# A change to a kernel

A Trainium2 kernel in raw Bass. Each change is traced through the code before it is run; then its result is given, and at the end why.

## The inputs

From the reference program:

~~~python
D_MODEL = 1024
BATCH = 1
SEQ = 256
DEPTH = 2
DEC_BATCH = 1
DEC_SEQ = 64
PAST_LEN = 256
CHUNK = 64
D_PLE = 256
N_ATT = (DEPTH + 1) // 2
N_REC = DEPTH // 2
HEAD_DIM = 64
FOX_HEADS = 8
Q_BLOCK = 128
SWA_HEADS = 8
SWA_KV_HEADS = 2
SWA_GROUP = SWA_HEADS // SWA_KV_HEADS
WINDOW = 128
WINDOW_CHUNKS = WINDOW // CHUNK
ML_HEADS = 4
ML_QK = 128
ML_V = 256
D_FF = 4096
CONV_W = 3
EPS = 1e-6
NEG = -1e30
ATT_SIZES = (FOX_HEADS * HEAD_DIM, FOX_HEADS * HEAD_DIM, FOX_HEADS * HEAD_DIM, FOX_HEADS, SWA_HEADS * HEAD_DIM, SWA_KV_HEADS * HEAD_DIM, SWA_KV_HEADS * HEAD_DIM)
REC_SIZES = (ML_HEADS * ML_QK, ML_HEADS * ML_QK, ML_HEADS * ML_V, ML_HEADS, ML_HEADS, ML_HEADS * ML_V)
ATT_IN = 3 * FOX_HEADS * HEAD_DIM + FOX_HEADS + SWA_HEADS * HEAD_DIM + 2 * SWA_KV_HEADS * HEAD_DIM
REC_IN = 2 * ML_HEADS * ML_QK + 2 * ML_HEADS * ML_V + 2 * ML_HEADS
ATT_OUT = (FOX_HEADS + SWA_HEADS) * HEAD_DIM
REC_OUT = ML_HEADS * ML_V
~~~

The reference program's inputs, by name, type and shape:

~~~text
x_prompt: float32 [1, 256, 1024]
x_sample: float32 [1, 64, 1024]
p_prompt: float32 [2, 1, 256, 256]
p_sample: float32 [2, 1, 64, 256]
cache_fox_k: float32 [1, 1, 256, 8, 64]
cache_fox_v: float32 [1, 1, 256, 8, 64]
cache_fox_logf: float32 [1, 1, 256, 8]
cache_swa_k: float32 [1, 1, 128, 2, 64]
cache_swa_v: float32 [1, 1, 128, 2, 64]
state_mlstm_c: float32 [1, 1, 4, 128, 256]
state_mlstm_n: float32 [1, 1, 4, 128]
state_mlstm_m: float32 [1, 1, 4]
state_ffn_conv: float32 [2, 1, 2, 4096]
ln_mix_pre: float32 [2, 1024]
ln_mix_post: float32 [2, 1024]
ln_ffn_pre: float32 [2, 1024]
ln_ffn_post: float32 [2, 1024]
w_att_in: float32 [1, 1024, 2312]
fox_fb: float32 [1, 8]
swa_sink: float32 [1, 8]
w_att_out: float32 [1, 1024, 1024]
w_rec_in: float32 [1, 1024, 3080]
rec_ig_b: float32 [1, 4]
rec_fg_b: float32 [1, 4]
rec_norm: float32 [1, 1024]
w_rec_out: float32 [1, 1024, 1024]
w_ffn_up: float32 [2, 1024, 8192]
ffn_conv_w: float32 [2, 3, 4096]
ffn_conv_b: float32 [2, 4096]
w_ffn_down: float32 [2, 4096, 1024]
w_ple: float32 [2, 256, 1024]
w_ple_gate: float32 [2, 1024, 1024]
~~~

## The kernel

This version passes the check below. Parts that the changes do not touch are left out, as marked.

~~~python
from contextlib import ExitStack
import concourse.bass as bass
from concourse import mybir
ACT = mybir.ActivationFunctionType
ALU = mybir.AluOpType
F32 = mybir.dt.float32
F32R = mybir.dt.float32r
X = mybir.AxisListType.X
P = 128
D = 1024
KT = D // P
TP, TS = 256, 64
T = TP + TS
# ... lines 14 to 25 left out
             + [("og", 2), ("og", 3), ("v", 6), ("v", 7)] + [("og", j) for j in range(4, 8)])
REC_COLS = [{"q": 0, "k": 512, "v": 1024, "og": 2056}[kind] + P * j for kind, j in REC_UNITS]
REC_AT = {unit: i for i, unit in enumerate(REC_UNITS)}
UNITS, at = {}, 0
for l, n_in in ((0, len(ATT_COLS)), (1, len(REC_COLS))):
    for name, n in ((f"in{l}", n_in), (f"out{l}", 8), (f"up{l}", 2 * FT), (f"down{l}", FT), (f"ple{l}", 2), (f"gate{l}", 8)):
        UNITS[name] = at
        at += n
# ... lines 34 to 40 stand in the diff
         ("S", 0), ("pe", 2), ("pe", 3), ("vt", 0), ("norm", 0), ("u", 6), ("narrow", 0), ("cache", 0), ("cache", 1),
         ("PT", 0), ("S", 1), ("par", 2), ("par", 3), ("u", 7), ("norm", 1), ("PV", 0), ("cache", 2), ("cache", 3), ("o", 0), ("u", 8),
         ("PT", 1), ("S", 2), ("lf", 0), ("u", 9), ("norm", 2), ("PV", 1), ("vt", 1), ("o", 1), ("u", 10)]
    for s in range(2, 6):
        e += [("PT", s), ("S", s + 1)]
        e += [("u", 2 * s + 7), ("norm", s + 1)] if s < 5 else [("norm", s + 1), ("u", 2 * s + 7)]
        e += [("PV", s)] + ([("vt", s - 1)] if s > 2 else [])
        e += [("o", s)] + ([("u", 2 * s + 8)] if s < 5 else [])
# ... lines 49 to 61 left out
def group_order():
    o = [("x", 0), ("x", 1), ("par", 1)] + [("x", j) for j in range(2, KT)] + [("in0", i) for i in range(4)]
# ... lines 64 to 91 left out
        o += [(f"out{l}", i) for i in range(2, 8)]
        o += [("Cp", h) for h in range(MH)] if l else [("kt", i) for i in range(5)]
        o += [(f"up{l}", i) for i in range(2 * FT)]
        o += [(f"down{l}", 0), (f"cs{l}", 0)] + [(f"down{l}", i) for i in range(1, 8)] + [(f"ple{l}", i) for i in range(8)]
        o += [(f"gate{l}", i) for i in range(8 if l == 0 else 7)]
    return o + [("y", 0), ("y", 1), ("y", 2), ("gate1", 7), ("y", 3), ("y", 4), ("y", 5), ("y_end", 0)]
GROUPS = {key: n for n, key in enumerate(group_order())}
assert len(GROUPS) == len(group_order())
# ... lines 100 to 105 stand in the diff
        b = fixed.get(key)
        if b is None:
            k = int(key[0] in upper)
            b = 4 * k + turn[k] % 4
            turn[k] += 1
        banks.append(b)
        previous.append(last.get(b))
# ... lines 113 to 117 left out
VECTOR_TILES = [j for j in range(KT) if j not in POOL_TILES]
def eights(stage, j):
    return 8 * (NORMS[stage] // 2) + j + 1
def encoder_step(nc, I, O):
    ctx = ExitStack()
    with ctx:
        def sb(name, shape, dt=F32):
            return ctx.enter_context(nc.sbuf_tensor(name, shape, dt))
        made = {}
        def sem(name):
            if name not in made:
                made[name] = ctx.enter_context(nc.semaphore(name))
            return made[name]
# ... lines 131 to 148 left out
        xtok = scratch("xtok", [P, 3, D])
# ... lines 150 to 153 left out
        wnr = scratch("wnr", [P, 2, KT, 8])
# ... lines 155 to 190 left out
        FrowR = scratch("FrowR", [104, TP + PAST + TS], F32R)
# ... lines 192 to 202 left out
        wide = scratch("wide", [P, KT, 100], F32R)
# ... lines 204 to 207 left out
        sdec = scratch("sdec", [P, MH, TS])
# ... lines 209 to 211 left out
        xT = sb("xT", [P, KT, T])
        hH = sb("hH", [P, KT, T], F32R)
        hL = sb("hL", [P, KT, T], F32R)
        mix = sb("mix", [P, KT, T])
        sqb = sb("sqb", [P, KT, T])
# ... lines 217 to 227 left out
        Frow = cv[:].rearrange("p s t -> p (s t)")[0:8, 0:TP + PAST + TS]
# ... lines 229 to 237 left out
        wnH = sb("wnH", [P, 2, KT, 8], F32R)
        wnL = sb("wnL", [P, 2, KT, 8], F32R)
        ident = sb("ident", [P, P])
        ones = sb("ones", [P, P])
# ... lines 242 to 250 left out
        bank = [ctx.enter_context(nc.psum_tensor(f"bank{i}", [P, 512], F32)) for i in range(8)]
# ... lines 252 to 254 left out
        def gid(name, i=0):
            return GROUPS[name, i]
        def gbank(g):
            return bank[BANKS[g]]
        def done(g):
            return bank_done[BANKS[g]]
        READ = {}
        def read_by(name, signal, n, earlier=0):
            for i in range(n):
                READ[gid(name, i)] = (signal, earlier + i + 1)
        for n, i in enumerate((1, 0, 2, 3)):
# ... lines 266 to 272 stand in the diff
                                ("vtok", "vtok_read", 8), ("Y", "Yn", 12), ("Cs", "C_new", MH), ("Cp", "Cp", MH), ("heads", "mo_f", 8)):
            read_by(name, signal, n)
        for i in range(6):
            READ[gid("y", i)] = ("ytok", i + 1)
        for l in range(2):
            for name, signal, n in (("cs", "csT", 1), ("ple", "ple_sb", 8), ("gate", "sigm", 8), ("out", "mixed", 8), ("down", "ffn_mixed", 8)):
                read_by(f"{name}{l}", signal, n, l * n)
            for i in range(2 * FT):
                READ[gid(f"up{l}", i)] = (("us" if i % 2 else "gp") + str(l), i // 2 + 1)
# ... lines 282 to 293 left out
        for gi in range(len(GROUPS)):
# ... lines 295 to 297 left out
        def bank_free(eng, g):
            if PREVIOUS[g] is not None:
                name, value = READ[PREVIOUS[g]]
                eng.wait_ge(sem(name), value)
        def bank_full(eng, g, it=0):
            signal, value = FULL[g]
            eng.wait_ge(signal, value + it)
        def y_columns(half):
            return slice(0, 512) if half == 0 else slice(512, 896)
# ... lines 307 to 309 left out
        def add_squares(eng, ops, stage):
            for j in range(1, KT - 1):
                k = (KT - 2) * NORMS[stage] + j
                eng.wait_ge(sem("sq"), 8 * NORMS[stage] + j + 1)
                if j > 1:
                    eng.wait_ge(sem("sq_added"), k - 1)
                ops.tensor_tensor(sqb[:, 0, :], sqb[:, 0, :], sqb[:, j, :], ALU.add).then_inc(sem("sq_added"), 1)
        def pieces(s):
            n = T if s > 3 else P + TS
            return [(4, 0, 0, P), (4, P, P, TP), (5, 0, 384, P), (5, P, 384 + P, TP), (6, 0, 768, n)]
# ... lines 320 to 328 stand in the diff
                if u >= R:
                    sp.wait_ge(lo_ready, u - R + 1)
                dst = raw[:, u % R, :].rearrange("p (k c) -> p k c", k=src.shape[1])
# ... lines 332 to 339 stand in the diff
                with sp.Fori(0, FT // 2) as it:
                    for s in range(4):
                        u = u0 + s
                        sp.wait_ge(lo_ready, it * 4 + (u - R + 1))
                        c = it * (2 * P) + (s // 2) * P + (s % 2) * FF
                        src = I["w_ffn_up"][l][:, bass.ds(c, P)].rearrange("(k p) c -> p k c", p=P)
                        dst = raw[:, u % R, :].rearrange("p (k c) -> p k c", k=KT)
                        sp.dma_start(dst, src).then_inc(raw_landed[u % R], 16)
                u0 = UNITS[f"down{l}"]
                with sp.Fori(0, KT) as it:
                    for s in range(4):
                        u = u0 + s
                        sp.wait_ge(lo_ready, it * 4 + (u - R + 1))
                        src = I["w_ffn_down"][l][s * D:(s + 1) * D, bass.ds(it * P, P)].rearrange("(k p) c -> p k c", p=P)
                        dst = raw[:, u % R, :].rearrange("p (k c) -> p k c", k=KT)
                        sp.dma_start(dst, src).then_inc(raw_landed[u % R], 16)
                for i in range(2):
                    load(UNITS[f"ple{l}"] + i, I["w_ple"][l][:, i * 512:(i + 1) * 512].rearrange("(k p) c -> p k c", p=P))
                for i in range(8):
                    load(UNITS[f"gate{l}"] + i, col_unit(I["w_ple_gate"][l], i * P))
            for half in range(2):
                c = y_columns(half)
                for t in range(3):
                    sp.wait_ge(sem("ytok"), 3 * half + t + 1)
                    dst = O["y_prompt"][0, t * P:t * P + P] if t < 2 else O["y_sample"][0]
                    sp.dma_start(dst[:, c], xtok[0:TOK[t][1], t, c]).then_inc(sem("y_stored"), 16)
            sp.wait_ge(sem("y_end"), 1)
            sp.dma_start(O["y_prompt"][0, :, 896:D].rearrange("(t p) c -> p t c", p=P), xtok[:, 0:2, 896:D]).then_inc(sem("y_stored"), 16)
            sp.wait_ge(sem("y_end"), 2)
            sp.dma_start(O["y_sample"][0, :, 896:D], xtok[0:TS, 2, 896:D]).then_inc(sem("y_stored"), 16)
            sp.wait_ge(sem("y_stored"), 16 * 8)
        @block.gpsimd
        def _(pool):
# ... lines 373 to 379 left out
            link(g.memset(ident[:], 0.0))
            link(g.affine_select(out=ident[:], in_=ident[:], compare_op=ALU.not_equal, fill=1.0, base=0,
# ... lines 382 to 385 left out
            g.memset(ones[:], 1.0).then_inc(sem("const"), 1)
# ... lines 387 to 399 left out
            link(g.tensor_copy(MS[0:64, TP:T], MFox[0:64, 256:320]))
            link(g.tensor_copy(MS[64:128, TP:T], MFox[64:128, 320:384]))
# ... lines 402 to 410 left out
            pool.dma_start(kcs[:], I["cache_swa_k"][0, 0].rearrange("p h d -> p (h d)")).then_inc(ld_band, 16)
            pool.dma_start(vcs[:], I["cache_swa_v"][0, 0].rearrange("p h d -> p (h d)")).then_inc(ld_band, 16)
            pool.dma_start(sinkb[:], I["swa_sink"][0:1, :].to_broadcast([P, NH])).then_inc(ld_band, 16)
            for l in range(2):
                pool.dma_start(petok[:, l, 0:2, :], I["p_prompt"][l, 0].rearrange("(t p) d -> p t d", p=P)).then_inc(ld_pe, 16)
                pool.dma_start(petok[0:TS, l, 2, :], I["p_sample"][l, 0]).then_inc(ld_pe, 16)
            for i, nm in enumerate(("w_att_in", "w_rec_in")):
                c = (1536, 2048)[i]
                pool.dma_start(wnr[:, i], I[nm][0][:, c:c + 8].rearrange("(k p) c -> p k c", p=P)).then_inc(sem("ld_narrow"), 16)
            pool.dma_start(prow[0:96, 0, :], I["ffn_conv_w"][0].rearrange("t (j c) -> (t j) c", c=P)).then_inc(par0, 16)
            pool.dma_start(prow[96:128, 0, :], I["ffn_conv_b"][0].rearrange("(j c) -> j c", c=P)).then_inc(par0, 16)
            inverse_rms("mixpre0")
            pool.dma_start(kcache[:], I["cache_fox_k"][0, 0].rearrange("(t p) h d -> p t (h d)", p=P)).then_inc(ld_cache, 16)
            pool.dma_start(bcol[:, 0:1], I["fox_fb"].rearrange("a h -> h a"), allow_slow_non_contiguous=True).then_inc(sem("ld_bias"), 16)
            pool.dma_start(bcol[0:4, 1:2], I["rec_ig_b"].rearrange("a h -> h a"), allow_slow_non_contiguous=True).then_inc(sem("ld_bias"), 16)
            pool.dma_start(bcol[0:4, 2:3], I["rec_fg_b"].rearrange("a h -> h a"), allow_slow_non_contiguous=True).then_inc(sem("ld_bias"), 16)
            pool.dma_start(bcol[0:4, 3:4], I["state_mlstm_m"][0].rearrange("a h -> h a"), allow_slow_non_contiguous=True).then_inc(sem("ld_bias"), 16)
            pool.dma_start(prow[0:96, 1, :], I["ffn_conv_w"][1].rearrange("t (j c) -> (t j) c", c=P)).then_inc(par, 16)
            pool.dma_start(prow[96:128, 1, :], I["ffn_conv_b"][1].rearrange("(j c) -> j c", c=P)).then_inc(par, 16)
            pool.dma_start(nrow[0:64, 1, :], I["state_ffn_conv"][1, 0].rearrange("r (j c) -> (r j) c", c=P)).then_inc(par, 16)
            for i, nm in enumerate(("ln_mix_pre", "ln_mix_post", "ln_ffn_pre", "ln_ffn_post")):
                pool.dma_start(nrow[64 + 8 * i:72 + 8 * i, 1, :], I[nm][1].rearrange("(j c) -> j c", c=P)).then_inc(par, 16)
            pool.dma_start(nrow[96:104, 1, :], I["rec_norm"][0].rearrange("(j c) -> j c", c=P)).then_inc(par, 16)
            pool.dma_start(vcache[:], I["cache_fox_v"][0, 0].rearrange("(t p) h d -> p t (h d)", p=P)).then_inc(ld_cache, 16)
            pool.dma_start(clf[:], I["cache_fox_logf"][0, 0].rearrange("(t p) h -> p t h", p=P)).then_inc(ld_cache, 16)
# ... lines 436 to 440 left out
            def post_pool(stage):
                inverse_rms(stage)
                pool.wait_ge(sem("rms_copied"), NORMS[stage] // 2 + 1)
                for i, j in enumerate(POOL_TILES):
# ... lines 445 to 447 left out
                    g.tensor_tensor(xT[:, j, :], xT[:, j, :], mix[:, j, :], ALU.add).then_inc(sem("x_pool"), 1)
            for l in range(2):
                if l == 0:
                    def spread_queries(s):
                        pool.wait_ge(sem("in_read0"), 3 + s if s < 4 else 7 + 3 * (s - 4))
                        tile = 4 + s if s < 4 else s - 4
                        g.tensor_copy(QB[0:64, s, 0:64], mix[0:64, tile, TP:T]).then_inc(sem("queries"), 1)
                        g.tensor_copy(QB[64:128, s, 64:128], mix[64:128, tile, TP:T]).then_inc(sem("queries"), 1)
                    pool.wait_ge(sem("in_read0"), 1)
                    for group in range(2):
                        for half in range(2):
                            g.tensor_copy(kdup[64 * half:64 * half + 64, group, :], kplain[64 * group:64 * group + 64, :]).then_inc(sem("keys_doubled"), 1)
# ... lines 460 to 466 left out
                    store(O["s_fox_logf"][0, 0], lftok[0:TS, 2, :])
# ... lines 468 to 471 left out
                    store(O["s_fox_v"][0, 0].rearrange("p h d -> p (h d)"), Vtok[0:TS, 2, :])
                    store(O["p_swa_v"][0, 0].rearrange("p h d -> p (h d)"), Stok[:, 1, P:2 * P])
                    store(O["s_swa_v"][0, 0, 64:128].rearrange("p h d -> p (h d)"), Stok[0:TS, 2, P:2 * P])
                else:
                    signal, value = FULL[gid("down0", 7)]
                    pool.wait_ge(signal, value)
                    g.memset(wide[:].bitcast(F32), 0.0)
                    g.memset(selM[:].bitcast(F32), 0.0).then_inc(sem("M_zero"), 1)
                    pool.dma_start(C[:, :, 0:DV], I["state_mlstm_c"][0, 0].rearrange("h k v -> k h v")).then_inc(sem("ld_state"), 16)
                    pool.dma_start(C[:, :, DV:DV + 1], I["state_mlstm_n"][0, 0].rearrange("h (k a) -> k h a", a=1),
                                   allow_slow_non_contiguous=True).then_inc(sem("ld_state"), 16)
                    pool.dma_start(m0[:], I["state_mlstm_m"][0].to_broadcast([P, MH])).then_inc(sem("ld_state"), 16)
# ... lines 484 to 495 left out
                    for e in recurrent_events():
                        if e[0] == "W":
                            h = e[1]
                            pool.wait_ge(sem("sdec"), h + 1)
                            bank_full(pool, gid("W", h))
                            g.tensor_tensor(mix[:, h, TP:T], mix[:, h, TP:T], sdec[:, h, :], ALU.mult).then_inc(sem("q_scaled"), 1)
# ... lines 502 to 508 left out
                    store(O["p_ml_m"][0].rearrange("a h -> h a"), G[32:36, TP - 1:TP], True)
# ... lines 510 to 516 left out
                if l == 0:
                    pool.wait_ge(sem("kt_read"), 5)
                    store(O["p_fox_k"][0, 0].rearrange("(t p) h d -> p t (h d)", p=P), Ktok[:, 0:2, :])
                    store(O["s_fox_k"][0, 0].rearrange("p h d -> p (h d)"), Ktok[0:TS, 2, :])
                    store(O["p_swa_k"][0, 0].rearrange("p h d -> p (h d)"), Stok[:, 1, 0:P])
                    store(O["s_swa_k"][0, 0, 64:128].rearrange("p h d -> p (h d)"), Stok[0:TS, 2, 0:P])
# ... lines 523 to 526 left out
                def ffn_round(it):
                    for s in range(2):
                        pool.wait_ge(sem(f"gelu{l}"), it * 2 + (s + 1))
                        pool.wait_ge(sem(f"us{l}"), it * 2 + (s + 1))
                        g.tensor_tensor(fb[:, s, 0:TP], cv[:, s, 0:TP], us[:, s, 0:TP], ALU.mult)
                        g.tensor_tensor(fb[:, s, TP:T], cv[:, s, TP + 2:T + 2], us[:, s, TP:T], ALU.mult)
# ... lines 533 to 547 left out
        def _(pe):
            mmul = nc.tensor.matmul
            trans = nc.tensor.transpose
            def block3(u, k, out, rh, rl, first, last, end):
                a, b = wh[:, u % R, k * P:(k + 1) * P], wl[:, u % R, k * P:(k + 1) * P]
                mmul(out, a, rh[:, k, :], start=first, stop=False)
                mmul(out, a, rl[:, k, :], start=False, stop=False)
                m = mmul(out, b, rh[:, k, :], start=False, stop=last)
# ... lines 556 to 564 left out
            def ahead(us, gs, rh, rl, hi_wait, lo_wait):
                for k in range(8):
                    hi_wait(k)
                    for u, gi in zip(us, gs):
# ... lines 569 to 571 left out
                        for w in (wh, wl):
                            mmul(gbank(gi)[:, 0:T], w[:, u % R, k * P:(k + 1) * P], rh[:, k, :], start=w is wh and k == 0, stop=False)
                    lo_wait(k)
                    for u, gi in zip(us, gs):
                        m = mmul(gbank(gi)[:, 0:T], wh[:, u % R, k * P:(k + 1) * P], rl[:, k, :], start=False, stop=k == 7)
# ... lines 577 to 580 left out
            def stats(stage):
                for j in (0, KT - 1):
                    if j:
                        pe.wait_ge(sem("sq"), 8 * NORMS[stage] + KT)
                    else:
                        pe.wait_ge(sem("sq_added"), (KT - 2) * (NORMS[stage] + 1))
                    for t, c in enumerate((0, P, T - P)):
                        m = mmul(bank[4][:, t:t + 1], sqb[:, j, c:c + P], ones[:, 0:1], start=j == 0 and t == 0, stop=j > 0,
                                 skip_group_check=True)
                m.then_inc(sem("sq_sum"), 1)
            def spread_rms(stage, b=5, signal="rms_rows"):
                for t, (t0, n) in enumerate(TOK):
                    pe.wait_ge(sem("diag"), 3 * NORMS[stage] + t + 1)
                    m = mmul(bank[b][:, t0:t0 + n], ones[:], diag[:, t, P - n:P], start=True, stop=True)
                m.then_inc(sem(signal), 1)
# ... lines 596 to 600 left out
            def turn_rows(gi, n_rows, src, col):
                for t, (t0, n) in enumerate(TOK):
                    m = trans(gbank(gi)[:, t0:t0 + n], src(t, n)[:, col * P:(col + 1) * P], ident[0:n, 0:n])
                m.then_inc(done(gi), 1)
            pe.wait_ge(sem("const"), 1)
            pe.wait_ge(sem("const_step"), 3)
            def parameters(i):
                l, rows = i // 2, (prow, nrow)[i % 2]
                n = (P, 96 + 8 * l)[i % 2]
# ... lines 610 to 628 stand in the diff
                pe.wait_ge(sem("narrow_split"), 1)
                out = gbank(gi)[0:8, 0:T]
                for k in range(KT):
                    mmul(out, wnH[:, l, k, :], hH[:, k, :], start=k == 0, stop=False)
                    mmul(out, wnH[:, l, k, :], hL[:, k, :], start=False, stop=False)
                    m = mmul(out, wnL[:, l, k, :], hH[:, k, :], start=False, stop=k == KT - 1)
                m.then_inc(done(gi), 1)
# ... lines 636 to 650 left out
            def input_attention():
                ahead([UNITS["in0"] + i for i in range(FIRST)], [gid("in0", i) for i in range(FIRST)], hH, hL,
                      *prenorm_waits("mixpre0"))
                in_unit(0, 2, lambda k: stats("mixpre0") if k == 5 else None)
                in_unit(0, 3, rms_at("mixpre0", 6))
# ... lines 656 to 690 left out
            def turn_cache(j):
# ... lines 692 to 697 left out
                for t in range(2 if j < 4 else 1):
                    m = trans(gbank(gi)[:, t * P:(t + 1) * P], kcache[:, t, j * P:(j + 1) * P] if j < 4 else kcs[:], ident[:])
                m.then_inc(done(gi), 1)
            def turn_forget():
# ... lines 702 to 704 left out
                for t, (t0, n) in enumerate(TOK):
                    trans(gbank(gi)[0:n, t * 8:t * 8 + 8], lfz[0][:, t0:t0 + n], ident[0:8, 0:8])
                for t in range(2):
                    m = trans(gbank(gi)[0:8, 64 + t * P:64 + (t + 1) * P], clf[:, t, :], ident[:])
                m.then_inc(done(gi), 1)
            def turn_tok(name, i):
# ... lines 711 to 713 left out
                pe.wait_ge(sem("in_read0"), (2 if i == 0 else 9 + 3 * (i - 1)) if name == "vt" else (1 if i == 0 else 8 + 3 * (i - 1)))
                for t, (t0, n) in enumerate(TOK):
                    m = trans(gbank(gi)[0:n, t * P:(t + 1) * P], src[:, t0:t0 + n], ident[:])
                m.then_inc(done(gi), 1)
            def scores(s):
# ... lines 719 to 721 left out
                if fox:
                    pe.wait_ge(sem("in_read0"), 8 + 3 * p)
# ... lines 724 to 727 left out
                else:
                    pe.wait_ge(sem("in_read0"), 3 + p)
# ... lines 730 to 736 left out
                if fox:
                    for t in range(2):
                        for half in range(2):
                            hf, h = 64 * half, 2 * p + half
                            mmul(bank[4 + half][:, t * P:t * P + (t + 1) * P], selR[hf:hf + 40, h:h + 1].to_broadcast([40, P]),
                                 FrowR[hf:hf + 40, 0:(t + 1) * P], start=t == 0, stop=False, skip_group_check=True)
                    mmul(bank[6][:, 0:T], selS[:, 2 * p:2 * p + 2, :].rearrange("p a b -> p (a b)"), FrowR[0:40, TP:TP + T],
                         start=True, stop=False, skip_group_check=True)
                for t in range(2):
                    for half in range(2):
                        hf = 64 * half
                        m = mmul(bank[4 + half][:, t * P:t * P + (t + 1) * P], q[hf:hf + 64, t * P:(t + 1) * P], k[hf:hf + 64, 0:(t + 1) * P],
# ... lines 749 to 752 left out
                mmul(bank[6][:, 0:w], QB[:, s, :], kc, start=not fox, stop=True, skip_group_check=True)
                mmul(bank[6][:, w:w + TS], QB[:, s, :], k[:, TP:T], start=False, stop=True, skip_group_check=True).then_inc(sem("s_done"), 1)
            def turn_weights(s):
                b = s % 2
                for half in range(2):
                    gi = gid(("pt_e", "pt_o")[half], s)
                    bank_free(pe, gi)
                    pe.wait_ge(sem("p_ready"), 5 * s + 2 * half + 2)
                    for i, c in enumerate((0, P, 2 * P)):
                        m = trans(gbank(gi)[:, i * P:(i + 1) * P], S_sb[:, b, 384 * half + c:384 * half + c + P], ident[:])
# ... lines 763 to 769 left out
                trans(gbank(gi)[0:64, n * P:(n + 1) * P], S_sb[:, b, 768 + n * P:768 + n * P + 64], ident[:]).then_inc(done(gi), 1)
# ... lines 771 to 813 left out
            def input_recurrent():
                for e in recurrent_events():
# ... lines 816 to 834 left out
                    elif name == "spread":
# ... lines 836 to 840 left out
                        mmul(gbank(gi)[:, 0:T], selM[:, h:h + 1].to_broadcast([36, P]), NM[:], start=True, stop=True).then_inc(done(gi), 1)
                    elif name == "W":
# ... lines 843 to 849 left out
                        mmul(b[0:TS, 384:448], k[:, TP:T], q[:, TP:T], start=True, stop=True).then_inc(done(gi), 1)
# ... lines 851 to 874 left out
                        pe.wait_ge(sem("P"), h + 1)
# ... lines 876 to 887 left out
                    elif name == "Cs":
# ... lines 889 to 892 left out
                        mmul(gbank(gi)[:, 0:DV + 1], Kg[0:TS, h, 2, :], Vaug[0:TS, h, 2, :], start=True, stop=True).then_inc(done(gi), 1)
# ... lines 894 to 900 left out
            for l in range(2):
# ... lines 902 to 940 left out
                for i in range(8):
# ... lines 942 to 946 left out
                    if i == 0:
                        gi = gid(f"cs{l}", 0)
                        bank_free(pe, gi)
                        trans(gbank(gi)[:, 0:P], cs[:].rearrange("p a j -> p (a j)"), ident[:]).then_inc(done(gi), 1)
                stats(f"ffnpost{l}")
                for i in range(8):
# ... lines 953 to 959 left out
                    for k in range(2):
                        c = k * 512 + (i % 4) * P
                        a, b = wh[:, u % R, c:c + P], wl[:, u % R, c:c + P]
                        mmul(out, a, peH[:, 2 * l + k, :], start=k == 0, stop=False)
                        mmul(out, a, peL[:, 2 * l + k, :], start=False, stop=False)
                        m = mmul(out, b, peH[:, 2 * l + k, :], start=False, stop=k == 1)
# ... lines 966 to 969 left out
                def turn_y(half):
                    tiles = range(4 * half, 4 + 3 * half)
                    for t, (t0, n) in enumerate(TOK):
                        gi = gid("y", 3 * half + t)
                        bank_free(pe, gi)
                        pe.wait_ge(sem("x_out1"), tiles[-1] + 1)
                        for i, j in enumerate(tiles):
                            m = trans(gbank(gi)[0:n, i * P:(i + 1) * P], xT[:, j, t0:t0 + n], ident[:])
                        m.then_inc(done(gi), 1)
                def turn_last_tile():
# ... lines 980 to 982 left out
                    for t, (t0, n) in enumerate(TOK):
                        m = trans(gbank(gi)[0:n, t * P:(t + 1) * P], xT[:, 7, t0:t0 + n], ident[:])
# ... lines 985 to 995 left out
        def _(act):
            A = nc.scalar.activation
            for i, nm in enumerate(("ln_mix_pre", "ln_mix_post", "ln_ffn_pre", "ln_ffn_post")):
                act.dma_start(nrow[64 + 8 * i:72 + 8 * i, 0, :], I[nm][0].rearrange("(j c) -> j c", c=P)).then_inc(sem("ld_norms0"), 16)
            act.dma_start(nrow[0:64, 0, :], I["state_ffn_conv"][0, 0].rearrange("r (j c) -> (r j) c", c=P)).then_inc(sem("ld_norms0"), 16)
            def hi(u, it=None):
                if it is None:
                    if u >= N_UNITS:
                        return
                    act.wait_ge(raw_landed[u % R], 16 * (u // R + 1))
                    if u >= R:
                        act.wait_ge(unit_used, u - R + 1)
                else:
                    act.wait_ge(raw_landed[u % R], it * 16 + 16 * (u // R + 1))
                    act.wait_ge(unit_used, it * 4 + (u - R + 1))
                A(wh[:, u % R, :], raw[:, u % R, :], ACT.Copy).then_inc(hi_ready, 1)
            def prenorm(l, j, col, between=None):
                A(hH[:, j, :], xT[:, j, :], ACT.Copy, scale=NC[:, l, col + j:col + j + 1]).then_inc(sem("h_hi"), 1)
                if between:
                    between()
                A(sqb[:, j, :], xT[:, j, :], ACT.Square).then_inc(sem("sq"), 1)
            def rms_for_pool(stage):
                act.wait_ge(sem("rms_again"), NORMS[stage] // 2 + 1)
                A(rstd2[:], bank[7][:, 0:T], ACT.Copy).then_inc(sem("rms_copied"), 1)
            def tok_copy(name, i):
                gi = gid(name, i)
                b = gbank(gi)
                bank_full(act, gi)
                dst, c = (Stok, P if name == "vt" else 0) if i == 0 else ((Vtok if name == "vt" else Ktok), (i - 1) * P)
                t = 1 if (name, i) == ("kt", 0) else 0
                A(dst[:, t:2, c:c + P], b[:, t * P:TP].rearrange("p (t c) -> p t c", c=P), ACT.Copy)
                A(dst[0:TS, 2, c:c + P], b[0:TS, TP:TP + P], ACT.Copy).then_inc(sem(f"{name}_read"), 1)
# ... lines 1028 to 1036 left out
            def pt_copy(s):
                gi = gid("pt_e", s)
                bank_full(act, gi)
                if s:
                    act.wait_ge(done(gid("o", s - 1)), s)
                A(PTe[:], gbank(gi)[:, 0:384], ACT.Copy).then_inc(sem("pt_e"), 1)
                gi = gid("pt_s", s)
                bank_full(act, gi)
                n = 2 if s > 3 else 1
                A(PTs[:, 0:n * P], gbank(gi)[:, 0:n * P], ACT.Copy)
                A(PTs[0:64, n * P:(n + 1) * P], gbank(gi)[0:64, n * P:(n + 1) * P], ACT.Copy).then_inc(sem("pt_s"), 1)
            def o_hi(s):
                gi = gid("o", s)
# ... lines 1050 to 1062 stand in the diff
                    if j == 3:
                        hi(3)
                act.wait_ge(sem("ld_narrow"), 32)
                A(wnH[:].rearrange("p a b c -> p (a b c)"), wnr[:].rearrange("p a b c -> p (a b c)"), ACT.Copy).then_inc(sem("narrow_hi"), 1)
                act.wait_ge(sem("const2"), 1)
                for r0 in range(0, P, 32):
                    ins = A(selR[r0:r0 + 8, :], ident[0:8, 0:8], ACT.Copy)
                ins.then_inc(sem("sel"), 1)
                act.wait_ge(sem("sel"), 1)
                A(selS[:], selR[0:40, :].bitcast(F32).unsqueeze(2).to_broadcast([40, NH, 64]), ACT.Copy).then_inc(sem("sel"), 1)
                for i in range(4):
                    hi(i + R)
                for name, i in attention_events():
                    if name == "u":
                        hi(i + R)
                    elif name == "S":
                        weights(i)
                        if i == 0:
                            act.wait_ge(sem("pe_f"), 4)
                            A(peH[:].rearrange("p a t -> p (a t)"), pef[:].rearrange("p a t -> p (a t)"), ACT.Copy).then_inc(sem("pe_hi"), 1)
                    elif name == "PT":
# ... lines 1084 to 1089 left out
                        elif i == 2:
                            act.wait_ge(sem("Frow"), 1)
                            A(FrowR[0:8, :], Frow, ACT.Copy)
                            A(FrowR[64:72, :], Frow, ACT.Copy).then_inc(sem("Frow_hi"), 1)
# ... lines 1094 to 1097 left out
            def input_recurrent():
                u0 = UNITS["in1"]
                act.wait_ge(sem("M_zero"), 1)
                for i, (part, c) in enumerate(((wnH, 0), (wnH, 4), (wnL, 0), (wnL, 4))):
                    ins = A(wide[:, :, 32 * i:32 * i + 4], part[:, 1, :, c:c + 4].bitcast(F32), ACT.Copy)
                ins.then_inc(sem("wide"), 1)
                A(selM[0:4, :], ident[0:4, 0:4], ACT.Copy)
                A(selM[32:36, :], ident[0:4, 0:4], ACT.Copy).then_inc(sem("sel_M"), 1)
                for e in recurrent_events():
                    name, a = e[0], e[1:]
                    if name == "unit":
                        i = a[0]
                        hi(u0 + i + R)
# ... lines 1111 to 1115 left out
                        elif i == 4:
                            act.wait_ge(sem("mu_ready"), 1)
                            A(NM[0:4, :], mu, ACT.Copy, scale=-1.0).then_inc(sem("mu_hi"), 1)
# ... lines 1119 to 1122 left out
                    elif name == "rows":
                        act.wait_ge(sem("rows_read"), 1)
                        A(tokG[:, 0:2, 32:36], tokG[:, 0:2, 32:36], ACT.Exp, scale=-1.0)
                        A(tokG[0:TS, 2, 32:36], tokG[0:TS, 2, 32:36], ACT.Exp, scale=-1.0).then_inc(sem("m_scales"), 1)
                    elif name == "narrow":
                        gi = gid("narrow1", 0)
                        bank_full(act, gi)
                        for part, dst in ((32, zf), (96, zl), (64, zi)):
                            ins = A(dst, gbank(gi)[part:part + 4, 0:T], ACT.Copy)
                        ins.then_inc(sem("z_parts"), 1)
                    elif name == "spread":
# ... lines 1134 to 1138 left out
                        A(sdec[:, h, :], gbank(gi)[:, TP:T], ACT.Exp, bias=m0[:, h:h + 1]).then_inc(sem("sdec"), 1)
                        for t, (c, w) in enumerate(((0, TP), (TP, P), (384, TS))):
# ... lines 1141 to 1143 left out
                    elif name == "ktok":
                        h = a[0]
                        gi = gid("ktok", h)
                        bank_full(act, gi)
                        act.wait_ge(sem("D"), h + 1)
                        for t, last in enumerate((TP - 1, 383, 447)):
                            n = TOK[t][1]
                            ins = A(Kg[0:n, h, t, :], gbank(gi)[0:n, t * P:(t + 1) * P], ACT.Copy, scale=Dm[0:n, h, last:last + 1])
                        ins.then_inc(sem("Kg"), 1)
                    elif name == "vtok":
                        h = a[0]
                        gi = gid("vtok", 2 * h)
                        bank_full(act, gi)
                        A(Vaug[:, h, 0:2, 0:DV], gbank(gi)[:, :].rearrange("p (t c) -> p t c", t=2), ACT.Copy).then_inc(sem("vtok_read"), 1)
                        gi = gid("vtok", 2 * h + 1)
                        bank_full(act, gi)
                        A(Vaug[0:TS, h, 2, 0:DV], gbank(gi)[0:TS, 0:DV], ACT.Copy).then_inc(sem("vtok_read"), 1)
                    elif name == "Y":
                        h = a[0]
                        if h >= 2:
                            bank_full(act, gid("heads", 2 * (h - 2) + 1))
                        for t in range(3):
                            n = TOK[t][1]
                            gi = gid("Y", 3 * h + t)
                            bank_full(act, gi)
                            A(Y[0:n, h % 2, t, :], gbank(gi)[0:n, 0:DV], ACT.Square, accum_out=yf["ss"][0:n, h % 2, t:t + 1]).then_inc(sem("Yss"), 1)
                    elif name == "heads":
                        for v in range(2):
                            j = 2 * a[0] + v
                            act.wait_ge(sem("mo_f"), j + 1)
                            A(OH[:, j, :], obuf[:, v, :], ACT.Copy).then_inc(sem("o_hi1"), 1)
            hi(0)
            for l in range(2):
# ... lines 1177 to 1180 left out
                for i in range(8):
                    gi = gid(f"out{l}", i)
                    bank_full(act, gi)
                    A(sqb[:, i, :], gbank(gi)[:, 0:T], ACT.Square).then_inc(sem("sq"), 1)
                    A(mix[:, i, :], gbank(gi)[:, 0:T], ACT.Copy, scale=NC[:, l, 72 + i:73 + i]).then_inc(sem("mixed"), 1)
                    hi(UNITS[f"out{l}"] + i + R)
                def prompt_state(h):
                    gi = gid("Cp", h)
                    bank_full(act, gi)
                    A(Cp[:, h, :], gbank(gi)[:, 0:DV + 1], ACT.Copy).then_inc(sem("Cp"), 1)
# ... lines 1191 to 1195 left out
                for j in range(KT):
# ... lines 1197 to 1204 left out
                def ffn_round(it, first=False):
# ... lines 1206 to 1209 left out
                    for s in range(2):
# ... lines 1211 to 1221 left out
                        A(FH[:, bass.ds(j, 1), :].rearrange("p a t -> p (a t)"), fb[:, s, :], ACT.Copy).then_inc(sem(f"f_hi{l}"), 1)
# ... lines 1223 to 1226 left out
                for i in range(8):
                    for q in range(4):
                        if q == 3:
# ... lines 1230 to 1232 left out
                            A(mix[:, i, :], gbank(gi)[:, 0:T], ACT.Copy, scale=NC[:, l, 88 + i:89 + i]).then_inc(sem("ffn_mixed"), 1)
                        hi(u0 + 4 * i + q + R)
                def ple_copy(i):
                    gi = gid(f"ple{l}", i)
                    bank_full(act, gi)
                    A(sqb[:, i, :], gbank(gi)[:, 0:T], ACT.Copy).then_inc(sem("ple_sb"), 1)
                def x_hi(i):
                    x_added(act, f"ffnpost{l}", i)
                    A(OH[:, i, :], xT[:, i, :], ACT.Copy).then_inc(sem("xs_hi"), 1)
# ... lines 1242 to 1255 left out
                for i in range(8):
# ... lines 1257 to 1261 left out
                    hi(UNITS[f"gate{l}"] + i + R)
# ... lines 1263 to 1265 left out
                    if l == 1 and i >= 6:
                        c = y_columns(i - 6)
                        for t, (_, n) in enumerate(TOK):
                            gi = gid("y", 3 * (i - 6) + t)
                            bank_full(act, gi)
                            A(xtok[0:n, t, c], gbank(gi)[0:n, 0:c.stop - c.start], ACT.Copy).then_inc(sem("ytok"), 1)
# ... lines 1272 to 1275 left out
        def _(dve):
# ... lines 1277 to 1285 left out
            def prenorm_lo(stage, l, j, col):
                dve.wait_ge(sem("h_hi"), eights(stage, j))
                V.scalar_tensor_tensor(out=hL[:, j, :], in0=xT[:, j, :], scalar=NC[:, l, col + j:col + j + 1],
                                       in1=hH[:, j, :].bitcast(F32), op0=ALU.mult, op1=ALU.subtract).then_inc(sem("h_lo"), 1)
            def mean_square(stage):
                dve.wait_ge(sem("sq_sum"), NORMS[stage] + 1)
                V.tensor_scalar(ms[:], bank[4][:, 0:3], 1.0 / D, EPS, ALU.mult, ALU.add).then_inc(sem("ms"), 1)
            def rms_diagonal(stage):
                dve.wait_ge(sem("rcol"), NORMS[stage] + 1)
                for t in range(3):
                    V.tensor_scalar(diag[:, t, :], ident[:], rcol[:, t:t + 1], None, ALU.mult).then_inc(sem("diag"), 1)
            def rms_rows(stage):
                dve.wait_ge(sem("rms_rows"), NORMS[stage] + 1)
                V.tensor_copy(rstd[:], bank[5][:, 0:T]).then_inc(sem("rstd"), 1)
                dve.wait_ge(sem("rstd"), NORMS[stage] // 2 + 1)
            def postnorm(stage, low, between):
# ... lines 1302 to 1307 left out
                for i, j in enumerate(VECTOR_TILES):
                    V.tensor_tensor(mix[:, j, :], mix[:, j, :], bank[5][:, 0:T], ALU.mult).then_inc(sem("post_vector"), 1)
                    dve.wait_ge(sem("post_vector"), k0 + i + 1)
                    V.tensor_tensor(xT[:, j, :], xT[:, j, :], mix[:, j, :], ALU.add).then_inc(sem("x_vector"), 1)
# ... lines 1312 to 1317 left out
            def scaled(l, i, dst, rows=slice(0, P), factor=None, src_rows=None, last=True, name=None):
# ... lines 1319 to 1327 left out
            def narrow(l, z):
                bank_full(dve, gid(f"narrow{l}", 0))
                s = sem(f"narrow_step{l}")
                scaled(l, 0, z[0], rows=slice(0, 8), last=False, name=f"narrow{l}").then_inc(s, 1)
# ... lines 1332 to 1340 left out
            def in0_read(i):
                bank_full(dve, gid("in0", i))
# ... lines 1343 to 1353 left out
            def scores_moved(s):
                fox, b = s > 3, s % 2
                if s >= 2:
                    bank_full(dve, gid("pt_s", s - 2))
# ... lines 1358 to 1360 left out
                masks = [MFox[:, 2 * P:], MFox[:, P:]] * 2 + [MS[:]] if fox else [MSwa[:, P:], MSwa[:]] * 2 + [MFox[:, 0:P + TS]]
                for i, (bk, c0, c, w) in enumerate(pieces(s)):
                    if i % 2 == 0:
                        dve.wait_ge(sem("s_done"), 3 * s + i // 2 + 1)
                    V.tensor_tensor_reduce(out=S_sb[:, b, c:c + w], in0=bank[bk][:, c0:c0 + w], in1=masks[i], scale=-1.0,
# ... lines 1366 to 1381 left out
            def pt_copy(s):
                gi = gid("pt_o", s)
                bank_full(dve, gi)
                if s:
                    dve.wait_ge(done(gid("o", s - 1)), s)
                V.tensor_copy(PTo[:], gbank(gi)[:, 0:384]).then_inc(sem("pt_o"), 1)
            def o_lo(s):
                dve.wait_ge(sem("o_hi0"), s + 1)
                j = K_ORDER[s]
                V.tensor_tensor(OL[:, j, :], gbank(gid("o", s))[:, 0:T], OH[:, j, :].bitcast(F32), ALU.subtract).then_inc(sem("o_lo0"), 1)
            def input_attention():
                def par_in(i):
# ... lines 1394 to 1416 stand in the diff
                add_squares(dve, V, "mixpre0")
                dve.wait_ge(sem("narrow_hi"), 1)
                V.tensor_tensor(wnL[:].rearrange("p a b c -> p (a b c)"), wnr[:].rearrange("p a b c -> p (a b c)"),
                                wnH[:].rearrange("p a b c -> p (a b c)").bitcast(F32), ALU.subtract).then_inc(sem("narrow_split"), 1)
                mean_square("mixpre0")
                lo(4)
                rms_diagonal("mixpre0")
                lo(5)
                rms_rows("mixpre0")
# ... lines 1426 to 1431 left out
                for name, i in attention_events():
# ... lines 1433 to 1435 left out
                    elif name == "par":
                        par_in(i)
                    elif name == "pe":
                        gi = gid("pe", i)
                        bank_full(dve, gi)
                        V.tensor_copy(pef[:, i, :], gbank(gi)[:, 0:T]).then_inc(sem("pe_f"), 1)
# ... lines 1442 to 1467 left out
            def cache_in(j):
                gi = gid("cache", j)
                bank_full(dve, gi)
# ... lines 1471 to 1473 left out
                for half in range(2):
                    for grp in range(2):
                        ins = V.tensor_copy(kcdup[64 * half:64 * half + 64, grp, :], gbank(gi)[64 * grp:64 * grp + 64, 0:P])
                ins.then_inc(sem("cache_read"), 1)
                for half in range(2):
                    src = sinkb[:].rearrange("p (a b) -> p a b", b=2)[:, :, half:half + 1]
                    rows = slice(64 * half, 64 * half + 64)
                    V.tensor_copy(sink5[:, :, 2 * half:2 * half + 1], src)
                    V.tensor_copy(sink5[:, :, 2 * half + 1:2 * half + 2], src)
# ... lines 1483 to 1486 left out
            def sum_forget():
                gi = gid("lf")
                bank_full(dve, gi)
# ... lines 1490 to 1496 left out
                total(0, TP, lfz[0][:, 0:TP], 0.0)
                total(TP, PAST, b[0:8, 64:64 + PAST], 0.0).then_inc(sem("lf_read"), 1)
                dve.wait_ge(sem("lf_read"), 1)
                total(TP + PAST, TS, lfz[0][:, TP:T], Frow[:, TP + PAST - 1:TP + PAST]).then_inc(sem("Frow"), 1)
            def gate_rows():
                s, gi = sem("narrow_step1"), gid("narrow1", 0)
                ps = gbank(gi)[0:4, 0:T]
                bank_full(dve, gi)
# ... lines 1505 to 1515 left out
            def running_rows():
# ... lines 1517 to 1522 left out
                for c, n in ((0, TP), (TP, TS)):
# ... lines 1524 to 1529 left out
                for c, n, first in ((0, TP, 0.0), (TP, TS, bcol[0:4, 3:4])):
# ... lines 1531 to 1535 left out
            def input_recurrent():
# ... lines 1537 to 1543 left out
                def in1_read(i):
                    bank_full(dve, gid("in1", i))
# ... lines 1546 to 1576 left out
                for e in recurrent_events():
# ... lines 1578 to 1600 left out
                    elif name == "rows":
# ... lines 1602 to 1605 left out
                        V.tensor_copy(tokG[0:TS, 2, :], src[0:TS, 2, :]).then_inc(sem("rows_read"), 1)
                    elif name == "spread":
# ... lines 1608 to 1611 left out
                        V.tensor_tensor(Dm[:, h, TP:448], gbank(gi)[:, P:T], MT[:, TP:448], ALU.add).then_inc(sem("D_raw"), 1)
                    elif name == "W":
# ... lines 1614 to 1620 left out
                        V.tensor_tensor(Pm[0:TS, h % 2, 384:448], gbank(gi)[0:TS, 384:448], Dm[0:TS, h, 384:448], ALU.mult).then_inc(sem("P"), 1)
# ... lines 1622 to 1644 left out
            for l in range(2):
# ... lines 1646 to 1660 left out
                def ffn_round(it, first=False):
                    for s in range(2):
# ... lines 1663 to 1668 left out
                        V.tensor_tensor(gp[:, s, 260:324], gbank(ga)[:, TP:T], rstd[:, TP:T], ALU.mult).then_inc(sem(f"gp{l}"), 1)
# ... lines 1670 to 1696 left out
                def x_lo(j):
                    dve.wait_ge(sem("xs_hi"), 8 * l + j + 1)
                    V.tensor_tensor(OL[:, j, :], xT[:, j, :], OH[:, j, :].bitcast(F32), ALU.subtract).then_inc(sem("xs_lo"), 1)
                u = UNITS[f"gate{l}"]
                postnorm(f"ffnpost{l}", x_lo, {0: u + 1, 2: u + 2, 4: u + 3})
                for i in range(8):
# ... lines 1703 to 1706 left out
                    V.tensor_tensor(xT[:, i, :], xT[:, i, :], sgb[:, i % 2, :], ALU.add).then_inc(sem(f"x_out{l}"), 1)
# ... lines 1708 to 1714 left out
            V.tensor_copy(xtok[:, 0:2, 896:D], gbank(gi)[:, 0:2 * P].rearrange("p (t c) -> p t c", t=2)).then_inc(sem("y_end"), 1)
            V.tensor_copy(xtok[0:TS, 2, 896:D], gbank(gi)[0:TS, 2 * P:3 * P]).then_inc(sem("y_end"), 1)
# ... lines 1717 to 1739 left out
~~~

## The check

Each version is built for the chip and then run in the instruction-level simulator with its race detector on. The run must end, and the outputs must be finite and agree with the reference within bounds. A version can fail by a data race, a semaphore race, a deadlock, NaN or inf, wrong values, a read of memory that it has not written, or a refusal by the build. The simulator fills memory that was never written with NaN and refuses most reads of bytes that still belong to an earlier tile.

## Change 1, to the kernel above

~~~diff
--- before.py
+++ after.py
@@ -34,7 +34,7 @@
 N_UNITS = at
 AHEAD = 3
 FIRST = 2
-WARM = 16
+WARM = 9
 K_ORDER = [4, 5, 6, 7, 0, 1, 2, 3]
 def attention_events():
     e = [("cache", 4), ("u", 4), ("pe", 0), ("pe", 1), ("par", 0), ("u", 5),
@@ -100,6 +100,7 @@
 def group_banks():
     fixed = {("pt_e", 7): 4, ("pt_o", 7): 5, ("pt_s", 7): 6}
     fixed.update({("o", s): 7 for s in range(8)})
+    fixed.update({("x", j): 4 + j % 4 for j in range(KT)})
     upper = ("rows", "spread", "W", "Y", "Cs")
     banks, turn, last, previous = [], [0, 0], {}, []
     for n, key in enumerate(group_order()):
@@ -266,7 +267,9 @@
             READ[gid("par", i)] = ("par_in", n + 1)
         for n, i in enumerate((4, 0, 1, 2, 3)):
             READ[gid("cache", i)] = ("cache_read", n + 1)
-        for name, signal, n in (("x", "x_in", 8), ("pe", "pe_f", 4), ("in0", "in_read0", 18),
+        for j in range(KT):
+            READ[gid("x", j)] = (("x_even", "x_odd")[j % 2], j // 2 + 1)
+        for name, signal, n in (("pe", "pe_f", 4), ("in0", "in_read0", 18),
                                 ("narrow0", "narrow_step0", 1), ("vt", "vt_read", 5), ("kt", "kt_read", 5), ("lf", "lf_read", 1),
                                 ("pt_e", "pt_e", 8), ("pt_o", "pt_o", 8), ("pt_s", "pt_s", 8), ("o", "o_lo0", 8), ("in1", "in_read1", 24),
                                 ("narrow1", "narrow_step1", 1), ("rows", "rows_read", 1), ("spread", "sdec", MH), ("W", "P", MH), ("ktok", "Kg", MH),
@@ -320,9 +323,10 @@
         block = ctx.enter_context(nc.Block())
         @block.sync
         def _(sp):
-            sp.dma_start(xtok[:, 0, :], I["x_prompt"][0, 0:P]).then_inc(sem("ld_x"), 16)
-            sp.dma_start(xtok[:, 1, :], I["x_prompt"][0, P:TP]).then_inc(sem("ld_x"), 16)
-            sp.dma_start(xtok[0:TS, 2, :], I["x_sample"][0]).then_inc(sem("ld_x"), 16)
+            def load_x(half):
+                c = slice(half * 512, (half + 1) * 512)
+                sp.dma_start(xtok[:, 0:2, c], I["x_prompt"][0].rearrange("(t p) d -> p t d", p=P)[:, :, c]).then_inc(sem("ld_x"), 16)
+                sp.dma_start(xtok[0:TS, 2, c], I["x_sample"][0][:, c]).then_inc(sem("ld_x"), 16)
             def col_unit(w, c):
                 return w[:, c:c + P].rearrange("(k p) c -> p k c", p=P)
             def load(u, src):
@@ -332,8 +336,12 @@
                 sp.dma_start(dst, src).then_inc(raw_landed[u % R], 16)
             for l in range(2):
                 w_in, cols, w_out = (I["w_att_in"], ATT_COLS, I["w_att_out"]) if l == 0 else (I["w_rec_in"], REC_COLS, I["w_rec_out"])
+                if l == 0:
+                    load_x(0)
                 for i, c in enumerate(cols):
                     load(UNITS[f"in{l}"] + i, col_unit(w_in[0], c))
+                    if (l, i) == (0, 0):
+                        load_x(1)
                 for i in range(8):
                     load(UNITS[f"out{l}"] + i, col_unit(w_out[0], i * P))
                 u0 = UNITS[f"up{l}"]
@@ -610,19 +618,21 @@
                 gi = gid("par", i)
                 bank_free(pe, gi)
                 trans(gbank(gi)[:, 0:n], rows[0:n, l, :], ident[0:n, 0:n]).then_inc(done(gi), 1)
-            for i in range(WARM):
-                mmul(bank[7][:, 0:P], ones[:], ident[:], start=True, stop=True)
-            pe.wait_ge(sem("ld_x"), 48)
+            def throwaway(n):
+                for i in range(n):
+                    mmul(bank[3][:, 0:P], ones[:], ident[:], start=True, stop=True)
+            throwaway(WARM)
             for j in range(KT):
+                if j % 4 == 0:
+                    pe.wait_ge(sem("ld_x"), 32 * (j // 4 + 1))
                 gi = gid("x", j)
                 bank_free(pe, gi)
                 turn_rows(gi, T, lambda t, n: xtok[0:n, t, :], j)
                 if j == 1:
                     pe.wait_ge(sem("ld_norms0"), 16 * 5)
                     parameters(1)
-                if j >= 3:
-                    for i in range(3):
-                        mmul(bank[7][:, 0:P], ones[:], ident[:], start=True, stop=True)
+                if j >= 4:
+                    throwaway(2)
             def narrow(l):
                 gi = gid(f"narrow{l}", 0)
                 bank_free(pe, gi)
@@ -1050,13 +1060,26 @@
                 bank_full(act, gi)
                 A(OH[:, K_ORDER[s], :], gbank(gi)[:, 0:T], ACT.Copy).then_inc(sem("o_hi0"), 1)
             def input_attention():
-                for j in range(KT):
-                    act.wait_ge(sem("x_in"), j + 1)
-                    if j == 0:
-                        act.wait_ge(sem("par_in"), 1)
+                def x_odd(j):
+                    gi = gid("x", j)
+                    bank_full(act, gi)
+                    A(xT[:, j, :], gbank(gi)[:, 0:T], ACT.Copy).then_inc(sem("x_odd"), 1)
+                def x_normed(j):
+                    act.wait_ge(sem(("x_even", "x_odd")[j % 2]), j // 2 + 1)
                     A(hH[:, j, :], xT[:, j, :], ACT.Copy, scale=NC[:, 0, 64 + j:65 + j]).then_inc(sem("h_hi"), 1)
-                    if j == 3:
-                        hi(1)
+                x_odd(1)
+                act.wait_ge(sem("par_in"), 1)
+                x_normed(0)
+                hi(1)
+                x_odd(3)
+                x_normed(1)
+                x_normed(2)
+                x_odd(5)
+                x_normed(3)
+                x_normed(4)
+                x_odd(7)
+                for j in range(5, KT):
+                    x_normed(j)
                 hi(2)
                 for j in range(KT):
                     A(sqb[:, j, :], xT[:, j, :], ACT.Square).then_inc(sem("sq"), 1)
@@ -1394,23 +1417,20 @@
                     bank_full(dve, gid("par", i))
                     n = (P, 96 + 8 * (i // 2))[i % 2]
                     V.tensor_copy((PC, NC)[i % 2][:, i // 2, 0:n], gbank(gid("par", i))[:, 0:n]).then_inc(sem("par_in"), 1)
-                def x_in(j):
+                def x_even(j):
                     gi = gid("x", j)
                     bank_full(dve, gi)
-                    V.tensor_copy(xT[:, j, :], gbank(gi)[:, 0:T]).then_inc(sem("x_in"), 1)
-                x_in(0)
-                x_in(1)
+                    V.tensor_copy(xT[:, j, :], gbank(gi)[:, 0:T]).then_inc(sem("x_even"), 1)
+                x_even(0)
                 par_in(1)
-                x_in(2)
-                x_in(3)
                 lo(0)
-                x_in(4)
-                x_in(5)
+                x_even(2)
                 lo(1)
-                x_in(6)
                 prenorm_lo("mixpre0", 0, 0, 64)
-                x_in(7)
-                for j in range(1, 8):
+                x_even(4)
+                prenorm_lo("mixpre0", 0, 1, 64)
+                x_even(6)
+                for j in range(2, 8):
                     prenorm_lo("mixpre0", 0, j, 64)
                 lo(2)
                 lo(3)
~~~

### Trace

1. The diff in order.
- `WARM`: 16 to 9.
- `group_banks`: `("x", j)` is fixed to bank `4 + j % 4`.
- READ: the x groups are released by `x_even` / `x_odd` at `j // 2 + 1`, replacing `x_in`.
- Sync queue: `xtok` is loaded as two column halves, two DMAs each, all on `ld_x`. The second half follows the load of unit 0.
- TensorE: dummy matmuls move from bank 7 to bank 3, with two after each j >= 4. `ld_x` is awaited at 32 (j = 0) and 64 (j = 4).
- ScalarE: evacuates odd x tiles and scales in a new order.
- VectorE: evacuates even tiles, with `prenorm_lo` interleaved.

2. Bank rotation. Before, x0..x7 and par1 took nine lower turns, so in0 0 got 9 % 4 = bank 1. Now only par1 takes a turn (bank 0), and in0 0 gets 1 % 4 = bank 1. in0 1, 2, 3 get banks 2, 3, 0 as before. Later lower banks do not move. x0..x7 sit in 4,5,6,7,4,5,6,7.

3. Do the dummies hit a live bank? Bank 3 first holds in0 2, which TensorE writes after the x loop with its own start. No x or par group is in bank 3, and no engine reads it before then. The dummy writes precede in0 2 on the same queue, where matmuls complete in program order. The j >= 4 dummies likewise avoid banks 4 to 7.

4. x bank reuse. x4 waits `x_even` >= 1, x5 `x_odd` >= 1, x6 `x_even` >= 2, x7 `x_odd` >= 2. VectorE runs x_even(0), par_in(1), lo(0), x_even(2). ScalarE runs x_odd(1), the `par_in` wait, x_normed(0), hi(1), x_odd(3). par1 is issued after x1 and needs only `ld_norms0`. hi(1) needs unit 1, loaded without a wait on any compute while u < R. No cycle appears.

5. Raw users of banks 4 and 5. `stats("mixpre0")` writes bank 4 after `sq_added` >= 6. That needs `sq` >= 7, hence squares issued after every x_normed, including the waits for `x_even` 4 and `x_odd` 4. x4's read is therefore over. `spread_rms` writes bank 5 later still, behind the same chain.

6. Split xT between engines. prenorm_lo(1) on VectorE reads xT 1, written by ScalarE. It waits `h_hi` >= 2, and x_normed(1) came after `x_odd` >= 1. x_normed(2) waits `x_even` >= 2; x_normed(7) waits `x_odd` >= 4. The `h_hi` order stays 0..7. `NC` is covered by `par_in` >= 1. Each x_odd has one PSUM source and an SBUF output, legal on ScalarE.

7. Literal counts on bank 7. `act.wait_ge(done(gid("o", s - 1)), s)` and its VectorE twin assume that the o groups are the first in bank 7. Now x3 and x7 have already raised that semaphore by 2, so o(s-1) completes at s + 2. For s = 5, the wait for 5 is met by o2, though PTe is still to be read for o4. Is anything else holding? `bank_full(act, gi)` waits for the PT s transposes, and for s up to 5 the event list puts PV(s-1) ahead of PT s. TensorE matmuls start and complete in program order, so that wait also covers the PV reads. For s = 6 and 7 the order is in lines left out. If PT 7 precedes PV 6 there, PTe is overwritten too early. The guard is weaker, but the printed lines do not settle a failure.

8. The `ld_x` counts. The sync queue issues, with no wait between them: prompt columns 0:512 (+16), sample columns 0:512 (+16), unit 0 (its own `raw_landed`), prompt columns 512:1024 (+16), sample columns 512:1024 (+16). `load` waits on `lo_ready` only for u >= R, so unit 0 separates nothing. All four `ld_x` DMAs can be in flight on one semaphore.

9. TensorE at j = 0 does `wait_ge(sem("ld_x"), 32)` and then transposes `xtok[0:n, t, 0:128]`. Is 32 reachable only by the first half? The Trainium skill's DMA page says that completion is not FIFO per issuing engine, and that each of up to 16 DMA engines posts its own +1. It also says that two DMAs in flight sharing one semaphore let a wait pass before the earlier data has landed. An example: the first prompt DMA stands at 14, its sample DMA at 16 and the second half's at 2. The sum is 32 while part of the first-half columns is missing. The 64-row sample DMA has k = 16 as well, so all four mix.

10. Does another wait close it? Before j = 0 TensorE passes only `const` and `const_step`, which Pool sets from constants. `ld_norms0` is awaited after j = 1 and counts other DMAs. The sync engine never waits on `ld_x`. Nothing closes it. Before the change, one wait for 48 took the entire total of three DMAs, so no partial sum could satisfy it. The second wait, 64, is likewise the full total and is sound.

11. Bytes. Each half writes `xtok` rows 0:128 of slots 0 and 1 and rows 0:64 of slot 2, 512 columns, and the two halves cover 1024. j = 0..3 read columns 0:512, so the data split itself is right. The y stores use `xtok` much later.

12. Weighing. The bank rotation, evacuation order and READ values hold. The stale literals on bank 7 are a possible later fault that depends on lines left out. The `ld_x` wait for 32, which increments of either half's DMAs can meet, stands on the printed lines at the very start of the kernel. The race detector should report it there as a semaphore race; the unordered `xtok` read is its consequence.

Verdict before the run: it fails with a semaphore race (chance of passing: 12 in 100).

### Result

The version failed with a semaphore race.

~~~text
SemaphoreRace: PE (I-954) waits for semaphore $115 ld_x >= 32, which can be met by SP (I-115) (incremented it to 16), SP (I-116) (incremented it to 32) and also by SP (I-118) (incremented it to 48), SP (I-119) (incremented it to 64): on hardware the wait may pass after either.
~~~

## Trying a fix

Steps 8 to 10 found this: PE (I-954) waits for `ld_x` >= 32, the first half's I-115 and I-116 share $115 with I-118 and I-119. Each half needs its own semaphore, awaited at 32. Step 7's stale bank 7 literals get the `FULL` values too.

~~~diff
--- before.py
+++ after.py
@@ -326,6 +326,6 @@
             def load_x(half):
                 c = slice(half * 512, (half + 1) * 512)
-                sp.dma_start(xtok[:, 0:2, c], I["x_prompt"][0].rearrange("(t p) d -> p t d", p=P)[:, :, c]).then_inc(sem("ld_x"), 16)
-                sp.dma_start(xtok[0:TS, 2, c], I["x_sample"][0][:, c]).then_inc(sem("ld_x"), 16)
+                sp.dma_start(xtok[:, 0:2, c], I["x_prompt"][0].rearrange("(t p) d -> p t d", p=P)[:, :, c]).then_inc(sem(f"ld_x{half}"), 16)
+                sp.dma_start(xtok[0:TS, 2, c], I["x_sample"][0][:, c]).then_inc(sem(f"ld_x{half}"), 16)
             def col_unit(w, c):
                 return w[:, c:c + P].rearrange("(k p) c -> p k c", p=P)
@@ -625,5 +625,5 @@
             for j in range(KT):
                 if j % 4 == 0:
-                    pe.wait_ge(sem("ld_x"), 32 * (j // 4 + 1))
+                    pe.wait_ge(sem(f"ld_x{j // 4}"), 32)
                 gi = gid("x", j)
                 bank_free(pe, gi)
@@ -1049,5 +1049,5 @@
                 bank_full(act, gi)
                 if s:
-                    act.wait_ge(done(gid("o", s - 1)), s)
+                    bank_full(act, gid("o", s - 1))
                 A(PTe[:], gbank(gi)[:, 0:384], ACT.Copy).then_inc(sem("pt_e"), 1)
                 gi = gid("pt_s", s)
@@ -1407,5 +1407,5 @@
                 bank_full(dve, gi)
                 if s:
-                    dve.wait_ge(done(gid("o", s - 1)), s)
+                    bank_full(dve, gid("o", s - 1))
                 V.tensor_copy(PTo[:], gbank(gi)[:, 0:384]).then_inc(sem("pt_o"), 1)
             def o_lo(s):
~~~

Each wait for 32 now takes the full total of the only two DMAs on its semaphore, so no other increment can meet it. `bank_full` counts x3 and x7 ahead of the o groups in bank 7, restoring the guard on `PTe` and `PTo`. One semaphore more is needed. The remaining risk is a left-out line that still uses `ld_x`, `x_in` or a literal count on banks 4 to 7; the printed chains otherwise hold. Chance of passing: 82 in 100.

The patched version passed the check.

The run confirms that the patched version passes the check; it was not run on a chip. Separate semaphores cure the race: each wait for 32 is now a full total, and both halves may still overlap. The two `bank_full` hunks were not tested alone, so no run shows that they were needed. They rest on the left-out lines that fill `FULL`, and restore the count without giving up any part of the change.

## Why change 1 failed

The deciding rule is on the Trainium skill's DMA page: completion is not FIFO per issuing engine, and a DMA raises its semaphore piecewise as its engines finish. When a later DMA's increments can count toward a partial total on a shared semaphore, reaching 32 here does not prove that the two earlier DMAs have landed. Before the change, these lines were protected by a single wait for the whole total.

A chip would be exposed too: the transposes of j = 0..3 could read stale `xtok` bytes, an effect the skill page reports measured on trn2 for DMAs sharing a semaphore. This kernel on a chip: not run.

The trace in hindsight. The verdict before the run was right. Steps 8 to 10 decided it. The example in step 9 adds up to 32 but is not a possible state. Both first-half DMAs use all 16 engines from one queue, and the DMA page says that an increment lands only after every earlier write from its engine. The sample DMA therefore cannot stand at 16 while the prompt DMA stands at 14. A possible state is 14 + 14 + 4 = 32, with two engines still behind on the first half, so the conclusion of step 9 holds.

Step 7 rested on left-out lines for s = 6 and 7. Its count holds: x3 and x7 raise bank 7's semaphore by 2, so the wait for s is met two groups early. The patched version replaces both literals, so its pass does not settle whether they would have failed. The bank rotation, the evacuation split and the READ values of steps 2 to 6 are unchanged in the patched version.

To carry over. When one load is split into parts that are awaited separately, check whether a wait for a partial total on a shared DMA semaphore can be met by a later part's increments. It cannot if the later part's increments are ordered after the wait, or after the increments that the wait counted. Otherwise give each part its own semaphore, or wait once for the whole total.
